# A change to a kernel

A Trainium2 kernel in raw Bass. Each change is traced through the code before it is run; then its result is given, and at the end why.

## The inputs

From the reference program:

~~~python
D_MODEL = 1024
BATCH = 1
SEQ = 512
DEPTH = 2
GRID_W = 64
CTX_LEN = 256
POOL_W = 256
POOL_WINDOWS = (2, 4, 8, 16)
POOL_GROUP = POOL_W // len(POOL_WINDOWS)
CONV_W = 256
CONV_K = 31
DIFF_W = 256
DIFF_HEADS = 4
DIFF_DH = DIFF_W // (2 * DIFF_HEADS)
NA_W = 256
NA_HEADS = 4
NA_DH = NA_W // NA_HEADS
NA_ROWS = 8
NA_COLS = 16
D_MIX = POOL_W + CONV_W + DIFF_W + NA_W
D_FF = 2816
N_MOD = 9
ROPE_BASE = 10000.0
EPS = 1e-6
LN_EPS = 1e-5
Q_BLOCK = 128
NEG_INF = -1e30
OFF_POOL = 0
OFF_CONV = OFF_POOL + POOL_W
OFF_DIFF = OFF_CONV + 2 * CONV_W
OFF_NA = OFF_DIFF + 3 * DIFF_W
D_IN = OFF_NA + 3 * NA_W
kernel_name = "hybrid_parallel_mixer_dit_block"
_drawn_inputs = setup_inputs
def setup_inputs(seed: int = 0) -> dict:
    key = jax.random.key(seed)
    ks = jax.random.split(key, 23)
    nrm = lambda k, shape, s: jax.random.normal(k, shape, jnp.float32) * s
    L, D = DEPTH, D_MODEL
    return {
        'x': nrm(ks[0], (BATCH, SEQ, D), 1.0),
        'c': nrm(ks[1], (BATCH, D), 1.0),
        'ctx': nrm(ks[2], (BATCH, CTX_LEN, D), 1.0),
        'c_ctx': nrm(ks[3], (D,), 1.0),
        'w_mod': nrm(ks[4], (L, D, N_MOD * D), 0.5 * D ** -0.5),
        'b_mod': nrm(ks[5], (L, N_MOD * D), 0.02),
        'g_norm': 1.0 + nrm(ks[6], (L, 3, D), 0.1),
        'ffn_in': nrm(ks[7], (L, 2, D, 2 * D_FF), D ** -0.5),
        'ffn_out': nrm(ks[8], (L, 2, D_FF, D), D_FF ** -0.5),
        'w_in': nrm(ks[9], (L, D, D_IN), D ** -0.5),
        'w_out': nrm(ks[10], (L, D_MIX, D), D_MIX ** -0.5),
        'pool_w': nrm(ks[11], (L, len(POOL_WINDOWS), POOL_GROUP, POOL_GROUP), POOL_GROUP ** -0.5),
        'pool_scale': 1.0 + nrm(ks[12], (L, POOL_W), 0.1),
        'conv_dw': nrm(ks[13], (L, CONV_K, CONV_W), CONV_K ** -0.5),
        'conv_dw_b': nrm(ks[14], (L, CONV_W), 0.02),
        'conv_ln_g': 1.0 + nrm(ks[15], (L, CONV_W), 0.1),
        'conv_ln_b': nrm(ks[16], (L, CONV_W), 0.02),
        'conv_pw': nrm(ks[17], (L, CONV_W, CONV_W), CONV_W ** -0.5),
        'conv_pw_b': nrm(ks[18], (L, CONV_W), 0.02),
        'diff_lambda': nrm(ks[19], (L, 4, DIFF_DH), 0.1),
        'diff_subln_g': 1.0 + nrm(ks[20], (L, 2 * DIFF_DH), 0.1),
        'na_rpb': nrm(ks[21], (L, NA_HEADS, 2 * NA_ROWS - 1, 2 * NA_COLS - 1), 0.1),
        'g_final': 1.0 + nrm(ks[22], (D,), 0.1),
    }
def setup_inputs(seed=0):
    import zlib
    import numpy as np
    out = dict(_drawn_inputs(seed))
    spreads = {}
    factors = {'pool_scale': 2.944,
     'conv_dw_b': 8.0,
     'conv_ln_g': 3.703,
     'conv_ln_b': 23.158,
     'conv_pw_b': 8.0,
     'diff_lambda': 5.851,
     'diff_subln_g': 3.66,
     'na_rpb': 45.157}
    for name, (base, spread) in spreads.items():
        noise = np.random.default_rng([zlib.crc32(name.encode()), seed]).standard_normal(out[name].shape)
        drawn = base * np.exp(spread * noise) if base else spread * noise
        out[name] = jnp.asarray(drawn.astype(out[name].dtype))
    for name, factor in factors.items():
        out[name] = (out[name] * factor).astype(out[name].dtype)
    return out
~~~

## The kernel

This version passes the check below. Parts that the changes do not touch are left out, as marked.

~~~python
import math
import numpy as np
import concourse.bass as bass
from concourse import mybir
F32 = mybir.dt.float32
F32R = mybir.dt.float32r
ALU = mybir.AluOpType
ACT = mybir.ActivationFunctionType
AX_X = mybir.AxisListType.X
P = 128
D = 1024
LAYERS = 2
LAT = 512
CTX = 256
TOK = LAT + CTX
DC = D // P
# ... lines 17 to 20 left out
GRID_W = 64
GRID_H = LAT // GRID_W
NA_COLS = 16
RPB_R = 15
RPB_C = 31
CONV_K = 31
HALO = CONV_K // 2
W = 256
WC = W // P
HEADS = 4
DH = 64
DIFF_DH = 32
EPS = 1e-6
# ... lines 34 to 40 stand in the diff
MOD_COLS = 256
MOD_BLOCKS = N_MOD * D // MOD_COLS
MOD_ALL = LAYERS * MOD_BLOCKS
MOD_STEPS = 2 * DC
MOD_FIRST = 2 * D // MOD_COLS
# ... lines 46 to 50 left out
POOL_LEN = PPAD + LAT + PPAD + CTX + PPAD
# ... lines 52 to 55 left out
        self.name, self.layer, self.half, self.group = name, layer, half, group
        self.pairs, self.kc, self.tokens, self.first = pairs, kc, tokens, first
        self.next_kc = 0
# ... lines 59 to 67 left out
    for layer in range(LAYERS):
        last = layer == LAYERS - 1
        for half in range(2):
# ... lines 71 to 78 left out
PHASES = plan_phases()
# ... lines 80 to 86 left out
MOD_PLAN = plan_mod_blocks()
# ... lines 88 to 110 left out
def z_segments(layer):
    if layer < LAYERS - 1:
# ... lines 113 to 115 left out
SEMAPHORES = [
    *(f"mod_first{b}" for b in range(MOD_FIRST)), "qk_hi", "qk_lo", "stacked0", "stacked1", "cond", "x_in", "first_step", "mod_rounded", "mod_parts",
    "inputs", "mixer_consts", "const_rows",
# ... lines 119 to 125 stand in the diff
    "pool_step", "pool_tables", "pool_d", "pool_mm", "pool_out", "mixer_weights", "blocks_zero",
    "v_turned", "v_ready0", "v_ready1", "band_raw", "band_step", "band_ready",
    "scores", "neg_max", "exp", "stat", "sums_inverted", "probs", "half_scaled", "turned", "probs_t", "pv", "head_out",
    "head_sq", "head_sum", "head_sqrt", "head_rstd", "head_norm", "final", "out_stored",
]
class Tally:
    def __init__(self, engine, sems):
        self.engine, self.sems, self.n = engine, sems, {}
    def wait(self, name, more=1):
        self.n[name] = self.n.get(name, 0) + more
        self.engine.wait_ge(self.sems[name], self.n[name])
    def skip(self, name, more=1):
        self.n[name] = self.n.get(name, 0) + more
# ... lines 139 to 141 left out
def trunk(nc, xT, cond, w_mod, b_mod, gains, g_final, w_up, w_down, w_in, w_out, pool_w, conv_pw,
          conv_vec, conv_taps, lam_in, subln, rpb, consts, rope, pool_inv, masks, out):
    sems = {name: nc.alloc_semaphore(name) for name in SEMAPHORES}
# ... lines 145 to 147 left out
        at = (at + 31) // 32 * 32 if at is not None else None
# ... lines 149 to 166 left out
    gain_f = place("gain_f", [P, DC])
# ... lines 168 to 170 left out
    gates = place("gates", [P, 2, DC])
    eps_t = place("eps_t", [P, 2])
    ones = place("ones", [P, P])
# ... lines 174 to 187 left out
    act_buf = place("act_buf", [P, TOK])
    hid_buf = place("hid_buf", [P, TOK])
    at_sq = cursor[0]
    sq = [place(f"sq{s}", [P, TOK]) for s in range(2)]
    at_rstd = cursor[0]
    rstd = place("rstd", [P, POOL_LEN])
    at_ssq = cursor[0]
    ssq = place("ssq", [P, TOK])
# ... lines 196 to 198 left out
    y_hi = place("y_hi", [P, DC, TOK], F32R)
    y_lo = place("y_lo", [P, DC, TOK], F32R)
# ... lines 201 to 209 left out
    o_final = place("o_final", [P, DC, LAT], at=at_y)
# ... lines 211 to 231 left out
    ps = nc.alloc_psum_tensor("ps", [P, 8 * 512], F32)
    slot = [ps[:, 0:1024], ps[:, 1024:2048]]
    turn = ps[:, 2048:3072]
    outs = ps[:, 3072:4096]
    mod_ps = ps[:, 3072:3080].rearrange("p (t c n) -> p t c n", t=2, c=2)
    mod_start_ps = ps[:, 3072:3072 + 4 * DC].rearrange("p (c t) -> p c t", t=2)
    slot_free = ["slot_free0", "slot_free1"]
# ... lines 239 to 246 stand in the diff
        return engine.Fori(a, b)
# ... lines 248 to 254 stand in the diff
        return sum(2 * len(attention_steps(n < LAYERS - 1)) for n in range(layer))
    def diff_scores(layer):
        return 2 * sum(s[0] == "diff" for s in attention_steps(layer < LAYERS - 1))
    def turned_before(layer):
        return sum(sum(len(s[2]) for s in attention_steps(n < LAYERS - 1)) for n in range(layer))
    with nc.Block() as block:
        @block.sync
        def _(sp):
            def load(dst, src, name="inputs"):
                sp.dma_start(dst, src).then_inc(sems[name], 16)
# ... lines 265 to 285 left out
                    sp.wait_ge(sems["split_lo"], 2 * i + (p.first + s - 1))
                sp.dma_start(raw[s][:, 0:p.kc, :], source(p, i, s)).then_inc(sems[raw_loaded[s]], 16)
            def stack_heads(layer):
                scored = scores_before(layer)
                per_head = diff_scores(layer) // HEADS
                for h in range(HEADS):
# ... lines 292 to 300 left out
                    for s in range(2):
# ... lines 302 to 304 left out
                        parts = {"q_hi": qk_hi[c][rows, 0:nq], "q_lo": qk_lo[rows, c, 0:nq],
                                 "k_hi": qk_hi[WC + c][rows, :], "k_lo": qk_lo[rows, WC + c, :]}
                        for tile, names in ((stacks[h][s], ("q_hi", "q_hi", "q_lo")), (stacks[h][2 + s], ("k_hi", "k_lo", "k_hi"))):
                            for r, name in enumerate(names):
                                src = parts[name]
                                n = nq if name[0] == "q" else TOK
                                sp.dma_start(tile[DIFF_DH * r:DIFF_DH * r + DIFF_DH, 0:n].bitcast(F32), src.bitcast(F32)).then_inc(sems[f"stacked{h % 2}"], 16)
            for p in PHASES:
# ... lines 313 to 315 left out
                if p.name == "mix_out":
                    for s in range(2):
                        fetch(p, 0, s)
                    stack_heads(p.layer)
                start = 1 if p is PHASES[0] or p.name == "mix_out" else 0
# ... lines 321 to 329 stand in the diff
            pool.memset(ones[:, :], 1.0).then_inc(sems["const_rows"], 1)
            pool.memset(eps_t[:, 0:1], EPS).then_inc(sems["const_rows"], 1)
            t.wait("const_rows", 2)
            pool.tensor_copy(one_r[:, :], ones[:, 0:2]).then_inc(sems["const_rows"], 1)
            pool.memset(eps_t[:, 1:2], LN_EPS).then_inc(sems["const_rows"], 1)
            def fetch_mod(b, wait=True):
                if wait:
                    pool.wait_ge(sems["mod_step"], MOD_STEPS * b - MOD_STEPS * MOD_FIRST)
                pool.dma_start(mod_raw[:, :, :], w_mod[b]).then_inc(sems["mod_raw"], 16)
            ones2 = ones[:, 0:1].rearrange("p (a b) -> p a b", a=1).to_broadcast([P, 2, MOD_COLS])
            def round_mod(b):
                pool.wait_ge(sems["mod_step"], MOD_STEPS * b - MOD_STEPS * (MOD_FIRST - 1))
                pool.tensor_tensor(mod_hi[:, :, :], mod_acc[:, :, :], ones2, ALU.mult).then_inc(sems["mod_rounded"], 1)
                pool.wait_ge(sems["mod_rounded"], b - (MOD_FIRST - 1))
                pool.tensor_tensor(mod_lo[:, :, :], mod_acc[:, :, :], mod_hi[:, :, :].bitcast(F32),
                                   ALU.subtract).then_inc(sems["mod_parts"], 1)
# ... lines 346 to 353 stand in the diff
                    a = DH * (g % 2)
                    pool.dma_start(pool_sb[a:a + DH, g // 2, a:a + DH], pool_w[layer, g]).then_inc(sems["mixer_weights"], 16)
                pool.dma_start(pw_sb[:, :, :], conv_pw[layer]).then_inc(sems["mixer_weights"], 16)
                pool.wait_ge(sems["y_lo"], y_count(layer, 1))
                for c, buf in enumerate((act_buf, hid_buf)):
                    pool.dma_start(buf[:, :], pool_inv[:, c, :]).then_inc(sems["pool_tables"], 16)
                t.wait("pool_tables", 32)
                def step(instruction):
                    instruction.then_inc(sems["pool_step"], 1)
                    t.wait("pool_step")
                parts = ((0, LAT, POOL_LAT0), (LAT, TOK, POOL_CTX0))[:1 if layer == LAYERS - 1 else 2]
# ... lines 365 to 413 left out
                for k, (kind, h, tiles, ctx, last) in enumerate(attention_steps(layer < LAYERS - 1)):
                    if kind == "na":
# ... lines 416 to 421 left out
                        elif na_step == 3:
# ... lines 423 to 425 left out
                    e = (k % 2) * 2 + 1
                    t.wait("sums_inverted")
# ... lines 428 to 445 stand in the diff
            def split_hi(p, i, s, ahead):
                kc = ahead
                if not kc:
                    return
                act.wait_ge(sems["unit_done"], 2 * i + (p.first + s + 1))
                act.wait_ge(sems[raw_loaded[s]], 16 * i + 16 * (p.first // 2 + 2))
                act.activation(w_hi[s][:, 0:kc, :], raw[s][:, 0:kc, :], ACT.Copy).then_inc(sems["split_hi"], 1)
            def square(src, s, tokens, wait_buffer):
# ... lines 454 to 477 stand in the diff
            for b in range(MOD_FIRST):
                act.dma_start(mod_start[:, b, :, :], w_mod[b]).then_inc(sems[f"mod_first{b}"], 16)
            t.wait("cond", 16)
            act.activation(cact[:, :, :], cvec[:, :, :], ACT.Silu).then_inc(sems["cond_silu"], 1)
            t.wait("x_in", 16)
            t.wait("const_rows", 4)
# ... lines 484 to 490 stand in the diff
                act.activation(w_hi[s][:, 0:DC, :], raw[s][:, 0:DC, :], ACT.Copy).then_inc(sems["split_hi"], 1)
            make_y(0, 0, TOK)
            def up(p, mods):
                n = p.tokens
                h0 = hidden[0]
                pair0 = p.first // 2
                def body(i, ahead):
                    act.wait_ge(sems["unit_done"], 2 * i + (p.first + 1))
                    act.activation(act_buf[:, 0:n], slot[0][:, 0:n], ACT.Silu).then_inc(sems["slot_free0"], 1)
                    split_hi(p, i, 0, ahead)
                    split_hi(p, i, 1, ahead)
                    act.wait_ge(sems["slot_free1"], i + (pair0 + 1))
                    act.activation(h_hi[:, i, 0:n], hid_buf[:, 0:n], ACT.Copy).then_inc(sems["hidden_hi"], 1)
                act.wait_ge(sems["y_lo"], y_made[0])
# ... lines 505 to 511 left out
            def down(p, mods, squares):
                n = p.tokens
                pair0 = p.first // 2
                s0 = ssq_made[0]
                def body(i, ahead):
                    for s in range(2):
                        split_hi(p, i, s, ahead)
                        if squares:
                            act.wait_ge(sems[slot_free[s]], i + (pair0 + 1))
# ... lines 521 to 533 stand in the diff
                        act.wait_ge(sems["unit_done"], 2 * i + (p.first + s + 1))
                        act.activation(z[:, 2 * i + s, 0:tokens], slot[s][:, 0:tokens], func).then_inc(sems[slot_free[s]], 1)
                        split_hi(p, i, s, ahead)
                for a, b, tokens in z_segments(p.layer):
                    func = ACT.Sigmoid if a == CONV_G // 2 else ACT.Copy
                    if b - a == 1:
                        body(a, tokens, func, p.kc if b < p.pairs else p.next_kc)
# ... lines 541 to 543 left out
            def mixer(layer):
# ... lines 545 to 642 left out
                for m in range(DC):
                    act.activation(y_hi[:, m, 0:n], mixed[m][:, 0:n], ACT.Copy).then_inc(sems["y_hi"], 1)
                y_made[0] += DC
            for p, (b0, mods) in zip(PHASES, MOD_PLAN):
                if p.name == "up":
                    up(p, mods)
# ... lines 649 to 666 stand in the diff
            y_made, ssq_made, squares_made, hidden = [0], [0], [0], [0]
            def split_lo(p, i, s, ahead):
                kc = ahead
                if not kc:
                    return
                dve.wait_ge(sems["split_hi"], 2 * i + (p.first + s + 3))
                dve.tensor_tensor(w_lo[s][:, 0:kc, :], raw[s][:, 0:kc, :], w_hi[s][:, 0:kc, :].bitcast(F32),
                                  ALU.subtract).then_inc(sems["split_lo"], 1)
            def mod_block(b):
                dve.wait_ge(sems["mod_raw"], 16 * b - 16 * (MOD_FIRST - 1))
                if not isinstance(b, int) or b > MOD_FIRST:
                    dve.wait_ge(sems["mod_sum"], b - (MOD_FIRST - 1))
                for k in range(DC):
                    for tok in range(2):
                        c = cact[:, tok, k:k + 1]
                        if k:
                            dve.wait_ge(sems["mod_step"], MOD_STEPS * b + (2 * k + tok - 1 - MOD_STEPS * MOD_FIRST))
                        if k == 0:
                            ins = dve.tensor_scalar(mod_acc[:, tok, :], mod_raw[:, k, :], c, None, ALU.mult)
                        else:
                            ins = dve.scalar_tensor_tensor(mod_acc[:, tok, :], mod_raw[:, k, :], c, mod_acc[:, tok, :],
                                                           ALU.mult, ALU.add)
                        ins.then_inc(sems["mod_step"], 1)
            def mod_finish(b):
                dve.wait_ge(sems["mod_sum"], b - (MOD_FIRST - 2))
                dve.tensor_tensor(mod_vec[:, :, bass.ds(2 * b, 2)], mod_ps[:, :, :, 0],
                                  mod_bias[:, :, bass.ds(2 * b, 2)].to_broadcast([P, 2, 2]),
                                  ALU.add).then_inc(sems["mod_vec"], 1)
            def add_squares(m_first, s, tokens, made):
                if m_first:
                    dve.tensor_copy(ssq[:, 0:tokens], sq[s][:, 0:tokens]).then_inc(sems["sum_squares"], 1)
# ... lines 698 to 729 stand in the diff
                h0 = hidden[0]
                def body(i, ahead, with_mod):
                    if with_mod:
                        mod_block(b0 + i)
                    split_lo(p, i, 0, ahead)
                    dve.wait_ge(sems["unit_done"], 2 * i + (p.first + 2))
                    dve.wait_ge(sems["slot_free0"], i + (pair0 + 1))
                    if h0 or not isinstance(i, int) or i:
                        dve.wait_ge(sems["hidden_lo"], i + h0)
                    else:
                        dve.wait_ge(sems["y_lo"], y_made[0])
                    dve.tensor_tensor(hid_buf[:, 0:n], act_buf[:, 0:n], slot[1][:, 0:n], ALU.mult).then_inc(sems["slot_free1"], 1)
                    split_lo(p, i, 1, ahead)
                    dve.wait_ge(sems["hidden_hi"], i + (h0 + 1))
                    dve.tensor_tensor(h_lo[:, i, 0:n], hid_buf[:, 0:n], h_hi[:, i, 0:n].bitcast(F32), ALU.subtract).then_inc(sems["hidden_lo"], 1)
                    if with_mod:
                        mod_finish(b0 + i)
# ... lines 747 to 753 left out
            def down(p, b0, mods, squares, gate):
                n = p.tokens
                s0, q0 = ssq_made[0], squares_made[0]
                mods_ready(p.layer, gate)
                a = mod_chunk(p.layer, gate)
                if p.group == 0:
# ... lines 760 to 766 stand in the diff
                        dve.wait_ge(sems["unit_done"], 2 * i + (p.first + s + 1))
                        for k, (lo, hi) in kinds(n):
                            ins = dve.scalar_tensor_tensor(x[:, 2 * i + s, lo:hi], slot[s][:, lo:hi],
                                                           gates[:, k, bass.ds(2 * i + s, 1)], x[:, 2 * i + s, lo:hi],
# ... lines 771 to 790 stand in the diff
                taps = [0]
                with_ctx = layer < LAYERS - 1
                conv_out = CONV_OUT if with_ctx else LAT
                def convolve(n):
                    for _ in range(n):
# ... lines 796 to 798 left out
                        src = conv_u[:, c, k:k + conv_out]
# ... lines 800 to 943 left out
                    dve.tensor_tensor(y_lo[:, m, 0:n], mixed[m][:, 0:n], y_hi[:, m, 0:n].bitcast(F32), ALU.subtract).then_inc(sems["y_lo"], 1)
                y_made[0] += DC
            t.wait("cond_silu")
            def first_sums(blocks):
                for j in blocks:
                    dve.wait_ge(sems[f"mod_first{2 * j + 1}"], 16)
                    for k in range(DC):
                        for tok in range(2):
                            src, c = mod_start[:, 2 * j + 1, k, :], cact[:, tok, k:k + 1]
# ... lines 953 to 961 left out
            for m in range(DC - 1):
                dve.wait_ge(sems["square"], m + 1)
                add_squares(m == 0, m % 2, TOK, m)
# ... lines 965 to 971 stand in the diff
                dve.wait_ge(sems["split_hi"], s + 1)
                dve.tensor_tensor(w_lo[s][:, 0:DC, :], raw[s][:, 0:DC, :], w_hi[s][:, 0:DC, :].bitcast(F32), ALU.subtract).then_inc(sems["split_lo"], 1)
            dve.wait_ge(sems["mod_sum"], 1)
# ... lines 975 to 1013 stand in the diff
                    for c in range(MOD_COLS // P):
                        for part in (mod_hi, mod_lo):
# ... lines 1016 to 1029 stand in the diff
                def body(i, first, with_mod, tokens):
                    def unit_ready(s):
# ... lines 1032 to 1046 stand in the diff
                    parts = [(a, b, False, tokens) for a, b, tokens in z_segments(p.layer)]
# ... lines 1048 to 1054 stand in the diff
                            body(i, False, with_mod, tokens)
            def mixer(layer):
                with_ctx = layer < LAYERS - 1
                n = TOK if with_ctx else LAT
                pairs_done = unit_pairs(layer, "mix_in") + Z_UNITS // 2
                for s in range(2):
                    pe.wait_ge(sems[slot_free[s]], pairs_done)
                for k in range(TOK // P):
                    if k >= 2:
                        t.wait(("v_ready0", "v_ready1")[k % 2])
                    for c in range(2 * WC):
                        src = z[:, (DIFF_V, DIFF_V + 1, NA_V, NA_V + 1)[c], P * k:P * k + P]
                        mm = pe.transpose(turn[:, 512 * (k % 2) + P * c:512 * (k % 2) + P * c + P], src, ident[:, :])
# ... lines 1068 to 1140 left out
                for k in range(len(steps) + 3):
# ... lines 1142 to 1161 left out
                    if pv_from is not None and pv_from <= k < pv_from + spread[heads]:
# ... lines 1163 to 1172 left out
                        for key, of_ctx in products[share * (k - pv_from):share * (k - pv_from + 1)]:
                            if of_ctx:
                                n_key = key - LAT // P
                                mm = pe.matmul(outs[rows, LAT:TOK], v_sb[:, key, col:col + DH], ctx_probs[heads % 2][:, n_key, :],
                                               start=(n_key == 0), stop=(key == TOK // P - 1))
                            else:
                                mm = pe.matmul(outs[rows, 0:LAT], v_sb[:, key, col:col + DH], probs_t[:, heads % 2, key, :],
# ... lines 1180 to 1189 left out
                t.skip("exp", 2)
                pe.wait_ge(sems["exp"], t.n["exp"])
            t.wait("cond_silu")
# ... lines 1193 to 1199 stand in the diff
                        mm = pe.matmul(mod_start_ps[:, MOD_COLS // P * b + c, :], mod_start[:, b, k, P * c:P * c + P],
                                       cact[:, :, k], start=(k == 0), stop=(k == DC - 1))
            t.wait("inputs", 16 * 11)
            for j in range(MOD_FIRST // 2):
                pe.wait_ge(sems["first_step"], MOD_STEPS * (j + 1))
                for tok in range(2):
                    for c in range(MOD_COLS // P):
# ... lines 1207 to 1231 stand in the diff
def _weight_units(w, groups=1):
    rows, cols = w.shape
    return w.reshape(groups, rows // groups // P, P, cols // P, P).transpose(0, 3, 2, 1, 4)
def _constants():
    pairsum = np.kron(np.eye(2), np.ones((DH, DH))).astype(np.float32)
# ... lines 1237 to 1246 left out
    scale = np.float32(DIFF_DH ** -0.5)
# ... lines 1248 to 1255 left out
    c0 = np.clip(q - NA_COLS // 2, 0, GRID_W - NA_COLS)[:, None]
# ... lines 1257 to 1263 left out
    tokens = np.concatenate([x[0], ctx[0]], 0)
# ... lines 1265 to 1268 left out
    bias = _feature_major(b_mod.reshape(-1))
# ... lines 1270 to 1301 left out
~~~

## The check

Each version is built for the chip and then run in the instruction-level simulator with its race detector on. The run must end, and the outputs must be finite and agree with the reference within bounds. A version can fail by a data race, a semaphore race, a deadlock, NaN or inf, wrong values, a read of memory that it has not written, or a refusal by the build. The simulator fills memory that was never written with NaN and refuses most reads of bytes that still belong to an earlier tile.

## Change 1, to the kernel above

~~~diff
--- before.py
+++ after.py
@@ -34,7 +34,7 @@
 LN_EPS = 1e-5
 POOL_WINDOWS = (2, 4, 8, 16)
 RPB_PAD = 64
-LAG = 3
+LAG = (3, 5)
 CONV_A, CONV_G, POOL_U, DIFF_Q, DIFF_K, DIFF_V, NA_Q, NA_K, NA_V = range(0, 18, 2)
 Z_UNITS = 18
 Z_COLUMNS = [W, 2 * W, 0, 3 * W, 4 * W, 5 * W, 6 * W, 7 * W, 8 * W]
@@ -119,7 +119,7 @@
     "raw_loaded0", "raw_loaded1", "split_hi", "split_lo", "unit_done", "slot_free0", "slot_free1",
     "mod_raw", "mod_sum", "mod_vec", "cond_silu", "mod_step",
     "hidden_hi", "hidden_lo", "square", "sum_squares", "norm_sum", "norm_sqrt", "rstd",
-    "normed", "affine", "y_hi", "y_lo", "scale_ready", "gates_ready",
+    "early_done", "updated", "normed0", "normed1", "affine", "y_hi", "y_lo", "scale_ready", "gates_ready",
     "rope_tables", "rope_step", "rope_done", "lam_in", "lam_exp", "lam_step", "lam_ready",
     "zeros", "conv_u", "conv_acc", "conv_mean", "conv_cent", "conv_sq", "conv_var", "conv_sqrt",
     "conv_rstd", "conv_norm", "conv_act", "conv_pw", "conv_out",
@@ -239,8 +239,16 @@
     raw_loaded = ["raw_loaded0", "raw_loaded1"]
     def spans(tokens):
         return ((0, LAT), (LAT, TOK)) if tokens == TOK else ((0, LAT),)
+    def halves(tokens):
+        return ((0, LAT, 0), (LAT, TOK, 1)) if tokens == TOK else ((0, LAT // 2, 0), (LAT // 2, LAT, 0))
     def kinds(tokens):
         return tuple(enumerate(spans(tokens)))
+    def next_norm(p):
+        if p.name == "mix_out":
+            return p.layer, 2
+        if p.half == 0:
+            return p.layer, 1
+        return (p.layer + 1, 0) if p.layer + 1 < LAYERS else None
     def mod_chunk(layer, i):
         return (layer * N_MOD + i) * DC
     def loop(engine, a, b):
@@ -248,7 +256,7 @@
     def lam_init(layer):
         return 0.8 - 0.6 * math.exp(-0.3 * layer)
     def y_count(layer, norm):
-        return DC * (4 * layer + norm + 1)
+        return 7 * DC * layer + 2 * DC * (norm + 1)
     def unit_pairs(layer, name):
         return next(p.first // 2 for p in PHASES if p.layer == layer and p.name == name)
     def scores_before(layer):
@@ -321,9 +329,10 @@
                 with loop(sp, start, p.pairs) as i:
                     for s in range(2):
                         fetch(p, i, s)
-            sp.wait_ge(sems["final"], DC)
-            sp.dma_start(out, o_final[:, :, :]).then_inc(sems["out_stored"], 16)
-            sp.wait_ge(sems["out_stored"], 16)
+            for half, (a, b, _) in enumerate(halves(LAT)):
+                sp.wait_ge(sems["final"], DC * (half + 1))
+                sp.dma_start(out[:, :, a:b], o_final[:, :, a:b]).then_inc(sems["out_stored"], 16)
+            sp.wait_ge(sems["out_stored"], 32)
         @block.gpsimd
         def _(pool):
             t = Tally(pool, sems)
@@ -346,8 +355,7 @@
             def mixer(layer, mods_before):
                 pool.wait_ge(sems["mod_step"], MOD_STEPS * (mods_before - MOD_FIRST))
                 pool.dma_start(rope_t[:, :, :], rope).then_inc(sems["rope_tables"], 16)
-                t.n["norm_sum"] = 1 + 3 * layer
-                t.wait("norm_sum")
+                pool.wait_ge(sems["norm_sum"], 2 * (2 + 3 * layer))
                 pool.memset(pool_sb[:, :, :], 0.0).then_inc(sems["blocks_zero"], 1)
                 t.wait("blocks_zero")
                 for g in range(4):
@@ -428,18 +436,35 @@
                     factor = nrsum[:, e - 1:e] if kind == "diff" else rsum[:, e:e + 1]
                     factor = factor.to_broadcast([P, keys.stop - keys.start])
                     pool.tensor_tensor(e_sb[:, e, keys], e_sb[:, e, keys], factor, ALU.mult).then_inc(sems["half_scaled"], 1)
-            for p, (b0, n) in zip(PHASES, MOD_PLAN):
+            def normalize(tokens):
+                a, b, _ = halves(tokens)[1]
+                norms[0] += 1
+                pool.wait_ge(sems["rstd"], 2 * norms[0])
+                for m in range(DC):
+                    if m >= 2:
+                        pool.wait_ge(sems["affine"], 2 * DC * (norms[0] - 1) + DC + m - 1)
+                    pool.tensor_tensor(sq[m % 2][:, a:b], x[:, m, a:b], rstd[:, a:b], ALU.mult).then_inc(sems["normed1"], 1)
+            norms = [0]
+            fetch_mod(MOD_FIRST, wait=False)
+            normalize(TOK)
+            fetched = MOD_FIRST + 1
+            for n_phase, (p, (b0, n)) in enumerate(zip(PHASES, MOD_PLAN)):
                 if p.name == "mix_in":
                     mixer(p.layer, b0)
                     pool.wait_ge(sems["rope_done"], p.layer + 1)
-                if b0 == MOD_FIRST:
-                    fetch_mod(b0, wait=False)
+                if n and b0 < fetched:
                     round_mod(b0)
                     b0, n = b0 + 1, n - 1
                 if n:
                     with loop(pool, b0, b0 + n) as b:
                         fetch_mod(b)
                         round_mod(b)
+                if p.name == "mix_out" or p.name == "down" and p.group == 1:
+                    if n_phase + 1 < len(PHASES) and MOD_PLAN[n_phase + 1][1]:
+                        fetch_mod(MOD_PLAN[n_phase + 1][0])
+                        fetched = MOD_PLAN[n_phase + 1][0] + 1
+                    if n_phase + 1 < len(PHASES):
+                        normalize(p.tokens)
         @block.scalar
         def _(act):
             t = Tally(act, sems)
@@ -454,24 +479,28 @@
                 if wait_buffer is not None:
                     act.wait_ge(sems["sum_squares"], wait_buffer)
                 act.activation(sq[s][:, 0:tokens], src, ACT.Square).then_inc(sems["square"], 1)
-            def norm_tail(tokens):
+            def root(tokens, half):
+                a, b, _ = halves(tokens)[half]
                 t.wait("norm_sum")
-                act.activation(rstd[:, 0:tokens], turn[:, 0:tokens], ACT.Sqrt, bias=eps_t[:, 0:1], scale=1.0 / D).then_inc(sems["norm_sqrt"], 1)
-            def make_y(layer, norm, tokens):
+                act.activation(rstd[:, a:b], turn[:, a:b], ACT.Sqrt, bias=eps_t[:, 0:1], scale=1.0 / D).then_inc(sems["norm_sqrt"], 1)
+            def make_y(layer, norm, tokens, after=None):
                 t.wait("scale_ready")
                 shift = mod_chunk(layer, 3 * norm)
-                for m in range(DC):
-                    buf = (act_buf, hid_buf)[m % 2]
-                    t.wait("normed")
-                    if m >= 2:
-                        act.wait_ge(sems["y_lo"], y_made[0] + m - 1)
-                    for k, (a, b) in kinds(tokens):
+                for half, (a, b, k) in enumerate(halves(tokens)):
+                    for m in range(DC):
+                        buf = (act_buf, hid_buf)[m % 2]
+                        t.wait(f"normed{half}")
+                        if m >= 2:
+                            act.wait_ge(sems["y_lo"], y_made[0] + half * DC + m - 1)
                         act.activation(buf[:, a:b], sq[m % 2][:, a:b], ACT.Identity,
                                        bias=mod_vec[:, k, shift + m:shift + m + 1],
                                        scale=scale1[:, k, m:m + 1]).then_inc(sems["affine"], 1)
-                    t.wait("affine", len(kinds(tokens)))
-                    act.activation(y_hi[:, m, 0:tokens], buf[:, 0:tokens], ACT.Copy).then_inc(sems["y_hi"], 1)
-                y_made[0] += DC
+                        t.wait("affine")
+                        if half == 0:
+                            act.activation(y_hi[:, m, a:b], buf[:, a:b], ACT.Copy).then_inc(sems["y_hi"], 1)
+                            if after:
+                                after(m)
+                y_made[0] += 2 * DC
             y_made = [0]
             ssq_made = [0]
             hidden = [0]
@@ -484,7 +513,8 @@
             for m in range(DC):
                 square(x[:, m, :], m % 2, TOK, m - 1 if m >= 2 else None)
             ssq_made[0] += DC - 1
-            norm_tail(TOK)
+            root(TOK, 0)
+            root(TOK, 1)
             t.wait("inputs", 16 * 11)
             for s in range(2):
                 act.wait_ge(sems[raw_loaded[s]], 16)
@@ -521,13 +551,38 @@
                             start = isinstance(i, int) and i == 0
                             square(x[:, 2 * i + s, 0:n], s, n, None if start else 2 * i + (s0 + s - 1))
                 for a, b, _ in segments(p.pairs, mods):
+                    if squares and b == p.pairs:
+                        continue
                     if b - a == 1:
                         body(a, p.kc if b < p.pairs else p.next_kc)
                     else:
                         with loop(act, a, b) as i:
                             body(i, p.kc)
-                if squares:
-                    ssq_made[0] += DC - 1
+            def down_last(p, norm):
+                i, s0 = p.pairs - 1, ssq_made[0]
+                (a0, b0, _), (a1, b1, _) = halves(p.tokens)
+                for s in range(2):
+                    t.wait("updated")
+                    act.wait_ge(sems["sum_squares"], s0 + 2 * i + s - 1)
+                    act.activation(sq[s][:, a0:b0], x[:, 2 * i + s, a0:b0], ACT.Square).then_inc(sems["square"], 1)
+                root(p.tokens, 0)
+                def second_square(s):
+                    act.wait_ge(sems[slot_free[s]], p.first // 2 + i + 1)
+                    act.activation(sq[s][:, a1:b1], x[:, 2 * i + s, a1:b1], ACT.Square).then_inc(sems["square"], 1)
+                split_hi(p, i, 0, p.next_kc)
+                second_square(0)
+                if norm is None:
+                    second_square(1)
+                    root(p.tokens, 1)
+                    return
+                def after(m):
+                    if m == 0:
+                        second_square(1)
+                        split_hi(p, i, 1, p.next_kc)
+                    if m == 3:
+                        root(p.tokens, 1)
+                make_y(*norm, p.tokens, after)
+                ssq_made[0] += DC
             def mix_in(p):
                 def body(i, tokens, func, ahead):
                     for s in range(2):
@@ -649,18 +704,13 @@
                 elif p.name == "down":
                     down(p, mods, squares=p.group == 1)
                     if p.group == 1:
-                        norm_tail(p.tokens)
-                        if p.half == 0:
-                            make_y(p.layer, 1, TOK)
-                        elif p.layer + 1 < LAYERS:
-                            make_y(p.layer + 1, 0, TOK)
+                        down_last(p, next_norm(p))
                 elif p.name == "mix_in":
                     mix_in(p)
                     mixer(p.layer)
                 else:
                     down(p, 0, squares=True)
-                    norm_tail(p.tokens)
-                    make_y(p.layer, 2, p.tokens)
+                    down_last(p, next_norm(p))
         @block.vector
         def _(dve):
             t = Tally(dve, sems)
@@ -698,32 +748,43 @@
                 else:
                     dve.wait_ge(sems["sum_squares"], made)
                     dve.tensor_tensor(ssq[:, 0:tokens], ssq[:, 0:tokens], sq[s][:, 0:tokens], ALU.add).then_inc(sems["sum_squares"], 1)
-            def norm_tail(tokens):
+            def invert_root(tokens, half):
+                a, b, _ = halves(tokens)[half]
                 t.wait("norm_sqrt")
-                dve.reciprocal(rstd[:, 0:tokens], rstd[:, 0:tokens]).then_inc(sems["rstd"], 1)
+                dve.reciprocal(rstd[:, a:b], rstd[:, a:b]).then_inc(sems["rstd"], 1)
                 t.wait("rstd")
             def mods_ready(layer, i):
                 dve.wait_ge(sems["mod_vec"], (mod_chunk(layer, i) + DC) // 2)
-            def make_y(layer, norm, tokens):
+            def make_scale(layer, norm):
                 mods_ready(layer, 3 * norm + 1)
                 a = mod_chunk(layer, 3 * norm + 1)
                 for tok in range(2):
                     ins = dve.scalar_tensor_tensor(scale1[:, tok, :], mod_vec[:, tok, a:a + DC], 1.0,
                                                    gain[:, 3 * layer + norm, :], ALU.add, ALU.mult)
                 ins.then_inc(sems["scale_ready"], 1)
-                parts = len(kinds(tokens))
+            def make_y(tokens, after=None):
+                (a0, b0, _), (a1, b1, _) = halves(tokens)
                 for m in range(DC + 1):
                     if m < DC:
                         if m >= 2:
-                            t.wait("affine", parts)
-                        dve.tensor_tensor(sq[m % 2][:, 0:tokens], x[:, m, 0:tokens], rstd[:, 0:tokens], ALU.mult).then_inc(sems["normed"], 1)
+                            t.wait("affine")
+                        dve.tensor_tensor(sq[m % 2][:, a0:b0], x[:, m, a0:b0], rstd[:, a0:b0], ALU.mult).then_inc(sems["normed0"], 1)
                     if m:
                         t.wait("y_hi")
                         buf = (act_buf, hid_buf)[(m - 1) % 2]
-                        dve.tensor_tensor(y_lo[:, m - 1, 0:tokens], buf[:, 0:tokens], y_hi[:, m - 1, 0:tokens].bitcast(F32),
+                        dve.tensor_tensor(y_lo[:, m - 1, a0:b0], buf[:, a0:b0], y_hi[:, m - 1, a0:b0].bitcast(F32),
                                           ALU.subtract).then_inc(sems["y_lo"], 1)
-                t.skip("affine", 2 * parts)
-                y_made[0] += DC
+                    if after:
+                        after(m)
+                t.skip("affine", 2)
+                for m in range(DC):
+                    t.wait("affine")
+                    buf = (act_buf, hid_buf)[m % 2]
+                    dve.tensor_copy(y_hi[:, m, a1:b1], buf[:, a1:b1]).then_inc(sems["y_hi"], 1)
+                    t.wait("y_hi")
+                    dve.tensor_tensor(y_lo[:, m, a1:b1], buf[:, a1:b1], y_hi[:, m, a1:b1].bitcast(F32),
+                                      ALU.subtract).then_inc(sems["y_lo"], 1)
+                y_made[0] += 2 * DC
             def up(p, b0, mods):
                 n = p.tokens
                 pair0 = p.first // 2
@@ -760,7 +821,7 @@
                     dve.tensor_scalar(gates[:, :, :], mod_vec[:, :, a:a + DC], 1.0 if p.name == "mix_out" else 0.5, None,
                                       ALU.mult).then_inc(sems["gates_ready"], 1)
                     t.wait("gates_ready")
-                def body(i, ahead, with_mod, first, last):
+                def body(i, ahead, with_mod, first):
                     if with_mod:
                         mod_block(b0 + i)
                     for s in range(2):
@@ -771,20 +832,66 @@
                                                            ALU.mult, ALU.add)
                         ins.then_inc(sems[slot_free[s]], 1)
                         split_lo(p, i, s, ahead)
-                        if squares and not (last and s == 1):
+                        if squares:
                             dve.wait_ge(sems["square"], 2 * i + (q0 + s + 1))
                             add_squares(first and s == 0, s, n, 2 * i + (s0 + s))
                     if with_mod:
                         mod_finish(b0 + i)
                 for lo_i, hi_i, with_mod in segments(p.pairs, mods):
+                    if squares and hi_i == p.pairs:
+                        continue
                     if hi_i - lo_i == 1:
-                        body(lo_i, p.kc if hi_i < p.pairs else p.next_kc, with_mod, lo_i == 0, hi_i == p.pairs)
+                        body(lo_i, p.kc if hi_i < p.pairs else p.next_kc, with_mod, lo_i == 0)
                     else:
                         with loop(dve, lo_i, hi_i) as i:
-                            body(i, p.kc, with_mod, False, False)
-                if squares:
-                    ssq_made[0] += DC - 1
-                    squares_made[0] += DC
+                            body(i, p.kc, with_mod, False)
+            def down_last(p, b0, mods, norm):
+                i, s0, q0 = p.pairs - 1, ssq_made[0], squares_made[0]
+                parts = halves(p.tokens)
+                with_mod = mods >= p.pairs
+                if with_mod:
+                    mod_block(b0 + i)
+                def update(s, half):
+                    lo, hi, k = parts[half]
+                    m = 2 * i + s
+                    return dve.scalar_tensor_tensor(x[:, m, lo:hi], slot[s][:, lo:hi], gates[:, k, m:m + 1], x[:, m, lo:hi],
+                                                    ALU.mult, ALU.add)
+                def add_square(half):
+                    lo, hi, _ = parts[half]
+                    dve.wait_ge(sems["square"], q0 + 2 * i + 1 + 2 * half)
+                    dve.wait_ge(sems["sum_squares"], s0 + 2 * i + half)
+                    dve.tensor_tensor(ssq[:, lo:hi], ssq[:, lo:hi], sq[0][:, lo:hi], ALU.add).then_inc(sems["sum_squares"], 1)
+                def second_update(s):
+                    dve.wait_ge(sems["unit_done"], 2 * i + p.first + s + 1)
+                    update(s, 1).then_inc(sems[slot_free[s]], 1)
+                for s in range(2):
+                    t.wait("early_done")
+                    update(s, 0).then_inc(sems["updated"], 1)
+                add_square(0)
+                if with_mod:
+                    mod_finish(b0 + i)
+                if norm:
+                    make_scale(*norm)
+                invert_root(p.tokens, 0)
+                ssq_made[0] += DC
+                squares_made[0] += DC + 2
+                if norm is None:
+                    second_update(0)
+                    second_update(1)
+                    add_square(1)
+                    return
+                def after(m):
+                    if m == 0:
+                        second_update(0)
+                        split_lo(p, i, 0, p.next_kc)
+                    if m == 1:
+                        second_update(1)
+                        add_square(1)
+                    if m == 2:
+                        split_lo(p, i, 1, p.next_kc)
+                    if m == 4:
+                        invert_root(p.tokens, 1)
+                make_y(p.tokens, after)
             def mix_in(p):
                 layer = p.layer
                 t.n["zeros"] = layer
@@ -965,7 +1072,8 @@
             ssq_made[0] += DC - 1
             squares_made[0] += DC
             first_sums(range(1, 2))
-            norm_tail(TOK)
+            invert_root(TOK, 0)
+            invert_root(TOK, 1)
             first_sums(range(2, MOD_FIRST // 2))
             dve.wait_ge(sems["inputs"], 16 * 11)
             for s in range(2):
@@ -975,39 +1083,37 @@
             for tok in range(2):
                 dve.tensor_tensor(mod_vec[:, tok, 0:2 * DC], mod_start_ps[:, :, tok], mod_bias[:, 0, 0:2 * DC],
                                   ALU.add).then_inc(sems["mod_vec"], MOD_FIRST // 2)
-            make_y(0, 0, TOK)
+            make_scale(0, 0)
+            make_y(TOK)
             for p, (b0, mods) in zip(PHASES, MOD_PLAN):
                 if p.name == "up":
                     up(p, b0, mods)
                 elif p.name == "down":
                     down(p, b0, mods, squares=p.group == 1, gate=2 if p.half == 0 else 8)
                     if p.group == 1:
-                        norm_tail(p.tokens)
-                        if p.half == 0:
-                            make_y(p.layer, 1, TOK)
-                        elif p.layer + 1 < LAYERS:
-                            make_y(p.layer + 1, 0, TOK)
+                        down_last(p, b0, mods, next_norm(p))
                 elif p.name == "mix_in":
                     mix_in(p)
                     mixer(p.layer)
                 else:
                     down(p, 0, 0, squares=True, gate=5)
-                    norm_tail(p.tokens)
-                    make_y(p.layer, 2, p.tokens)
-            for m in range(DC):
-                dve.scalar_tensor_tensor(o_final[:, m, :], x[:, m, 0:LAT], gain_f[:, m:m + 1], rstd[:, 0:LAT],
-                                         ALU.mult, ALU.mult).then_inc(sems["final"], 1)
+                    down_last(p, 0, 0, next_norm(p))
+            for half, (a, b, _) in enumerate(halves(LAT)):
+                if half:
+                    invert_root(LAT, 1)
+                for m in range(DC):
+                    dve.scalar_tensor_tensor(o_final[:, m, a:b], x[:, m, a:b], gain_f[:, m:m + 1], rstd[:, a:b],
+                                             ALU.mult, ALU.mult).then_inc(sems["final"], 1)
         @block.tensor
         def _(pe):
             t = Tally(pe, sems)
             y_made, hidden, ssq_made, squares_made = [0], [0], [0], [0]
-            def product(s, k, kc, rhs_hi, rhs_lo, tokens):
+            def product(s, k, kc, rhs_hi, rhs_lo, ranges):
                 for n, (w, r) in enumerate(((w_hi, rhs_hi), (w_lo, rhs_hi), (w_hi, rhs_lo))):
-                    for a, b in spans(tokens):
+                    for a, b in ranges:
                         mm = pe.matmul(slot[s][:, a:b], w[s][:, k, :], r[:, k, a:b],
                                        start=(k == 0 and n == 0), stop=(k == kc - 1 and n == 2))
-                if k == kc - 1:
-                    mm.then_inc(sems["unit_done"], 1)
+                return mm
             def mod_reduce(b):
                 pe.wait_ge(sems["mod_parts"], b - (MOD_FIRST - 1))
                 for tok in range(2):
@@ -1016,14 +1122,33 @@
                             mm = pe.matmul(mod_ps[:, tok, c, :], part[:, tok, P * c:P * c + P], one_r[:, :],
                                            start=(part is mod_hi), stop=(part is mod_lo))
                 mm.then_inc(sems["mod_sum"], 1)
-            def norm_reduce(tokens):
-                ssq_made[0] += DC - 1
-                squares_made[0] += DC
+            def norm_reduce(tokens, half):
+                a, b, _ = halves(tokens)[half]
                 for src, last in ((ssq, False), (sq[1], True)):
                     pe.wait_ge(sems["square" if last else "sum_squares"], (squares_made if last else ssq_made)[0])
-                    for a, b in spans(tokens):
-                        mm = pe.matmul(turn[:, a:b], ones[:, :], src[:, a:b], start=not last, stop=last)
+                    mm = pe.matmul(turn[:, a:b], ones[:, :], src[:, a:b], start=not last, stop=last)
                 mm.then_inc(sems["norm_sum"], 1)
+            def run_last(p, b0, with_mod, rhs_hi, rhs_lo):
+                i = p.pairs - 1
+                (a0, c0, _), (a1, c1, _) = halves(p.tokens)
+                for s in range(2):
+                    pe.wait_ge(sems["split_lo"], 2 * i + p.first + s + 1)
+                    pe.wait_ge(sems[slot_free[s]], p.first // 2 + i)
+                    for k in range(p.kc):
+                        mm = product(s, k, p.kc, rhs_hi, rhs_lo, [(a0, c0)])
+                    mm.then_inc(sems["early_done"], 1)
+                if with_mod:
+                    mod_reduce(b0 + i)
+                for s in range(2):
+                    for k in range(p.kc):
+                        if s == 0 and k == p.kc // 2:
+                            ssq_made[0] += DC - 1
+                            squares_made[0] += DC
+                            norm_reduce(p.tokens, 0)
+                        mm = product(s, k, p.kc, rhs_hi, rhs_lo, [(a1, c1)])
+                    mm.then_inc(sems["unit_done"], 1)
+                ssq_made[0] += 1
+                squares_made[0] += 2
             def run(p, b0, mods, rhs_hi, rhs_lo, ready, made):
                 pair0 = p.first // 2
                 follows_norm = p.name == "mix_in" or p.name == "up" and p.group == 0
@@ -1032,15 +1157,30 @@
                         pe.wait_ge(sems["split_lo"], 2 * i + (p.first + s + 1))
                         if pair0 or not first:
                             pe.wait_ge(sems[slot_free[s]], i + pair0)
-                    lag = LAG if first and follows_norm else p.kc
-                    for step in range(lag + p.kc):
-                        for s, k in ((0, step), (1, step - lag)):
-                            if 0 <= k < p.kc:
-                                if k == 0:
-                                    unit_ready(s)
+                    if first and follows_norm:
+                        parts = [h for h in halves(p.tokens) if h[1] <= tokens]
+                        for half, (a, b, _) in enumerate(parts):
+                            for step in range(LAG[half] + p.kc):
+                                if half == 0 and step == 3 and pair0:
+                                    norm_reduce(p.tokens, 1)
+                                for s, k in ((0, step), (1, step - LAG[half])):
+                                    if 0 <= k < p.kc:
+                                        if k == 0 and half == 0:
+                                            unit_ready(s)
+                                        if s == 0:
+                                            pe.wait_ge(sems[ready], made + half * DC + k + 1)
+                                        mm = product(s, k, p.kc, rhs_hi, rhs_lo, [(a, b)])
+                                        if k == p.kc - 1 and half == len(parts) - 1:
+                                            mm.then_inc(sems["unit_done"], 1)
+                        pe.wait_ge(sems[ready], made + 2 * DC)
+                    else:
+                        for s in range(2):
+                            unit_ready(s)
+                            for k in range(p.kc):
                                 if first and s == 0:
                                     pe.wait_ge(sems[ready], made + k + 1)
-                                product(s, k, p.kc, rhs_hi, rhs_lo, tokens)
+                                mm = product(s, k, p.kc, rhs_hi, rhs_lo, spans(tokens))
+                            mm.then_inc(sems["unit_done"], 1)
                     if with_mod:
                         mod_reduce(b0 + i)
                 if p.name == "mix_in":
@@ -1048,7 +1188,9 @@
                 else:
                     parts = [(a, b, with_mod, p.tokens) for a, b, with_mod in segments(p.pairs, mods)]
                 for a, b, with_mod, tokens in parts:
-                    if b - a == 1:
+                    if b == p.pairs and (p.name == "mix_out" or p.name == "down" and p.group == 1):
+                        run_last(p, b0, with_mod, rhs_hi, rhs_lo)
+                    elif b - a == 1:
                         body(a, a == 0, with_mod, tokens)
                     else:
                         with loop(pe, a, b) as i:
@@ -1193,7 +1335,10 @@
             for b in range(0, MOD_FIRST, 2):
                 if b == MOD_FIRST // 2:
                     t.wait("const_rows", 4)
-                    norm_reduce(TOK)
+                    ssq_made[0] += DC - 1
+                    squares_made[0] += DC
+                    norm_reduce(TOK, 0)
+                    norm_reduce(TOK, 1)
                 pe.wait_ge(sems[f"mod_first{b}"], 16)
                 for c in range(MOD_COLS // P):
                     for k in range(DC):
@@ -1207,25 +1352,24 @@
                         mm = pe.matmul(mod_start_ps[:, MOD_COLS // P * (2 * j + 1) + c, tok:tok + 1],
                                        mod_start_acc[:, j, tok, P * c:P * c + P], ones[:, 0:1], start=True, stop=True)
             mm.then_inc(sems["mod_sum"], 1)
-            y_made[0] += DC
+            y_made[0] += 2 * DC
             for p, (b0, mods) in zip(PHASES, MOD_PLAN):
                 if p.name in ("up", "mix_in", "mix_out"):
                     if p.name != "up" or p.group == 0:
-                        made = y_made[0] - DC
+                        made = y_made[0] - (DC if p.name == "mix_out" else 2 * DC)
                     run(p, b0, mods, y_hi, y_lo, "y_lo", made)
                     if p.name == "mix_in":
                         mixer(p.layer)
                         y_made[0] += DC
                     if p.name == "mix_out":
-                        norm_reduce(p.tokens)
-                        y_made[0] += DC
+                        y_made[0] += 2 * DC
                     if p.name == "up":
                         hidden[0] += p.pairs
                 else:
                     run(p, b0, mods, h_hi, h_lo, "hidden_lo", hidden[0] - FG)
                     if p.group == 1:
-                        norm_reduce(p.tokens)
-                        y_made[0] += DC
+                        y_made[0] += 2 * DC
+            norm_reduce(LAT, 1)
 def _feature_major(a):
     a = a.reshape(a.shape[:-1] + (-1, P))
     return np.ascontiguousarray(np.moveaxis(a, -1, 0))
~~~

### Trace

1. The diff in order:
 - `LAG` becomes `(3, 5)`. Semaphores `early_done`, `updated`, `normed0` and `normed1` are new.
 - `halves` gives (0,512),(512,768) for TOK and (0,256),(256,512) for LAT. `next_norm` is new, and `y_count` changes.
 - SP stores `out` in two DMAs.
 - Pool gets `normalize` for the second half and an early `fetch_mod`. It waits on `norm_sum` at 2*(2+3*layer).
 - ACT gets `root`, a per-half `make_y` and `down_last`.
 - DVE gets `invert_root`, `make_scale`, a two-part `make_y` and `down_last`.
 - PE gets a ranged `product`, a per-half `norm_reduce`, `run_last` and a half loop in `run`.
 - PSUM touched: slot 0 is banks 0-1, slot 1 banks 2-3, `turn` banks 4-5.

2. Square counts, with pairs = 4, so i = 3. DVE bodies add m=0..5, giving s0+6. `add_square(0)` waits for s0+6 and gives s0+7. `add_square(1)` waits for s0+7 and gives s0+8. PE adds DC-1 = 7 before half 0 and then 1. ACT squares: 6, then 2, then 2, which is 10. PE adds 8 then 2, and DVE adds DC+2. The waits q0+7 and q0+9 select `sq[0]` of each half. The counts agree.

3. y counts. The two norms before the mixer give 16 each, the mixer 8, the third norm 16: 56 = 7*DC per layer. `y_count(layer, 1)` = 56*layer+32 is reached. PE's `made` is y_made-8 for mix_out and y_made-16 otherwise, which matches.

4. `affine`: ACT gives 8 per half. DVE waits for 6, skips 2, then waits 8 times. Pool at m=2 of the first norm waits for 0+8+1 = 9, the affine of m=0 in half 1, so `sq[0]`'s second half is free. Pool's operands `sq`, `x` and `rstd` are SBUF, which is legal there.

5. Are two engines' increments of `y_hi` a semaphore race? ACT increments only for half 0, and DVE has waited for all eight before its own `tensor_copy`. Each DVE increment is waited for before the next, so every count has one meaning.

6. Does the new overlap deadlock?
 - PE in the next phase waits for `split_lo` of s=0 at step 0. DVE's `after(0)` supplies it.
 - At step 3 `norm_reduce(p.tokens, 1)` needs the last square. ACT's `after(0)` makes it once `slot_free1` comes from DVE's `after(1)`, which needs y_hi of m=0 and `unit_done`, which PE has already given.
 - The steps before it need y_lo of m=0..2, made in DVE trips 1..3.
 - ACT's `root` at m=3 and DVE's `invert_root` at m=4 follow.
 - `unit_ready(1)` needs `after(2)`. No cycle appears.

7. Overwrites of `y_hi` in mix_out, where PE still reads y. `make_y` writes columns a0:b0 after both `early_done` values, while PE reads a1:b1. The second half is written only after `rstd` of half 1, which depends on PE's `norm_reduce` of half 1, issued after those matmuls. Disjoint, then ordered. `w_hi[s]` is rewritten only after `unit_done`, now attached to the second-half products.

8. `turn` with LAT: both halves lie in bank 4. ACT reads 0:256 in `root(...,0)` and PE later writes 256:512. PE waits for the `square` increments of half 1, which ACT issues after that root. ScalarE's queue is strict FIFO, so this dependency is carried by later work of the same engine.

9. Slot banks in `run_last` with TOK: first-half products write 0:512 (bank 0 for s=0), second-half products write 512:768 (bank 1). DVE's `update(0,0)` reads bank 0 while PE writes bank 2 or bank 1. No shared bank.

10. The same with LAT, used by layer 1's mix_out and final down (`norm_reduce(LAT, 1)` and `halves(LAT)` at the end confirm the token count). The first half of slot 0 is 0:256 and the second 256:512. At 4 bytes, both fit in the first 2048 bytes, so both are bank 0, on all partitions.
 - PE writes slot 0 first half and increments `early_done`. DVE runs `t.wait("early_done")` and `update(0, 0)`, reading `slot[0][:, 0:256]` and incrementing `updated`.
 - PE meanwhile writes slot 1's first half, then starts `product(0, 0, ..., [(256, 512)])` in bank 0.

11. Does any PE wait stand between DVE's read and that write? Before slot 1, PE waits for `split_lo` of the unit and `slot_free1` at `first // 2 + i`. Both come from the preceding DVE body, before `update(0,0)`. mix_out has no `mod_reduce` (DVE is called with mods 0). `updated` is waited for by ACT only. The first tie back is `norm_reduce(p.tokens, 0)` at s=0, k == kc//2 = 4 for mix_out. It waits for the squares that follow both updates, but k=0..3 of slot 0's second half have by then been issued. Slot 1's second half comes after that wait and is ordered; slot 0's is not.

12. Does disjointness of columns help? The Trainium skill's PSUM page says a TensorE write and a VectorE read in one bank and quadrant at once raise a collision even at disjoint columns, and that guarding must be by bank and quadrant. In usual timing slot 1's 24 first-half matmuls for kc=8 give DVE room to finish, but nothing enforces it. `start=True` on the second half clears only written bits, so the finished first-half sums stay intact and values are not harmed.

13. The remaining places: with LAT in `run`, half 0 of both slots finishes before half 1 starts, and no reader appears until `unit_done`. Layer 1's mix_in may keep one part, and `made + 2 * DC` then covers the rest. Pool's `norm_sum` waits are 4 and 10, against two and five norms finished. Output waits of 8, 16 and 32 match their increments.

14. Weighing: counts, waits and buffer reuse hold. The one fault found is the unordered pair in bank 0 during layer 1's mix_out, repeated in the final down: DVE's `update(0, 0)` against PE's second-half product. It depends on the detector treating PSUM by bank; a detector by bytes or by actual overlap would let it through. The forecast is a PSUM bank conflict.

Verdict before the run: it fails with a data race (chance of passing: 42 in 100).

### Result

The version failed with a data race.

~~~text
PsumBankConflict: PSUM bank conflict (core 0): PE WRITE(ps) and the earlier DVE READ(ps) both use PSUM bank 0, partitions 0-31, and nothing orders them: the earlier instruction is DVE instruction #2383 and engine PE is only synchronized with DVE instructions through #2381.
Prior Instruction I-8123 : DVE TensorScalarPtr wait:S[early_done]>=9 out=[dt.float32@x_49_set+4608:[[6144, 128], [1, 256]]] in=[dt.float32@ps_set:[[4096, 128], [1, 256]], dt.float32@gates_68_set+6:[[16, 128], [1, 1]], dt.float32@x_49_set+4608:[[6144, 128], [1, 256]]] op0=AluOpType.mult reverse0=False op1=AluOpType.add reverse1=False apply_transpose=False is_tensor_scalar_addr=False is_scalar_tensor_tensor=True is_tensor_tensor_scan=False negate_second_output=False  update:S[updated]++1
Current Instruction I-16277 :  PE Matmult out=[dt.float32@ps_set+256:[[4096, 128], [1, 256]]] in=[dt.float32r@y_hi_93_set+256:[[6144, 128], [1, 256]], dt.float32r@w_hi0_52_set:[[1408, 128], [1, 128]]] start_tensor_calc=True stop_tensor_calc=False tile_size=(128, 128) tile_position=(0, 0) 
~~~

## Trying a fix

Step 11 found it: PE I-16277 writes `ps+256` in bank 0, while DVE #2383 (I-8123, `update(0, 0)`) is unordered because PE has seen only #2381. PE must wait for `updated` before each second half; waiting in `run_last` cures mix_out and final down alike.

~~~diff
--- before.py
+++ after.py
@@ -1141,4 +1141,5 @@
                     mod_reduce(b0 + i)
                 for s in range(2):
+                    t.wait("updated")
                     for k in range(p.kc):
                         if s == 0 and k == p.kc // 2:
~~~

Each `run_last` takes two `updated` counts, the number DVE gives, so PE's second-half write into a slot follows DVE's read of its first half. The updates need only `early_done`, which PE has already issued for both slots, so no cycle arises. The same `turn` bank is ordered through the squares. The remaining risk is a fault in later phases that this stop hid. Chance of passing: 83 in 100.

The patched version passed the check.

The pass confirms that PE's wait for `updated` orders the pair; the patched version was not run on a chip. It cures the fault but orders more than needed: in TOK phases it also holds PE's write to bank 1 until `update(0, 0)` has read bank 0, although the two share no bank. "PE must wait" "before each second half" is too strong: slot 1 was already ordered by `norm_reduce`. "The updates need only `early_done`" omits `mod_block`, which runs first when `with_mod` is true.

## Why change 1 failed

The Trainium skill's PSUM page states the rule: a PE write and a VectorE access to one bank and quadrant must be ordered, disjoint columns included. Before the change `unit_done` followed a slot's last product, and PE wrote that slot again only after `slot_free`, so DVE never read a slot that PE was still filling.

On a chip an actual overlap raises `PSUM_COLLISION` and can corrupt the read. How often they overlap is not run.

The trace in hindsight. Steps 10 and 11 decided it. The message settles step 14's doubt about a detector by bytes. Step 12 is false in "values are not harmed": `start=True` does spare the finished sums, but the PSUM page says that a colliding read mostly returns wrong data. Step 8 leaves a gap: the first half-1 write to `turn` waits for `sum_squares`. The order still holds, because `add_square(1)` first waits for `square` at q0+9, issued by ACT after `root`. Step 13's "may keep one part" rests on left-out lines. The final down as a second case is likely: the failing run stopped before it, and the patched version passes with the wait there too.

To carry over. When a PSUM tile is split so that another engine reads one part while PE writes the next, compute each part's bank for every token count: a split on a bank edge at 768 tokens can fall inside one bank at 512. If the parts share a bank and quadrant, find the PE wait that covers the read.
